# A change to a kernel

A Trainium2 kernel in raw Bass. Each change is traced through the code before it is run; then its result is given, and at the end why.

## The inputs

From the reference program:

~~~python
D_MODEL = 1024
BATCH = 1
SEQ = 512
DEPTH = 1
CHUNK = 64
EPS = 1e-6
SSM_WIDTH = 512
SSM_GROUP = 16
SSM_GROUPS = SSM_WIDTH // SSM_GROUP
SSM_STATE = 64
DT_MIN = 1e-3
DT_MAX = 1e-1
ATT_HEADS = 8
HEAD_DIM = 128
ATT_WIDTH = ATT_HEADS * HEAD_DIM
Q_BLOCK = 128
N_BRANCHES = 2
IN_SPLITS = (
    SSM_WIDTH,
    SSM_WIDTH + ATT_WIDTH,
    SSM_WIDTH + 2 * ATT_WIDTH,
    SSM_WIDTH + 3 * ATT_WIDTH,
    SSM_WIDTH + 3 * ATT_WIDTH + ATT_HEADS,
    SSM_WIDTH + 3 * ATT_WIDTH + ATT_HEADS + D_MODEL,
)
IN_COLS = SSM_WIDTH + 3 * ATT_WIDTH + ATT_HEADS + N_BRANCHES * D_MODEL
PEER_HEADS = 8
PEER_KEYS = 128
PEER_EXPERTS = PEER_KEYS * PEER_KEYS
PEER_QUERY = 256
PEER_HALF = PEER_QUERY // 2
PEER_TOPK = 16
TOKEN_BLOCK = 128
DEPTH_2 = 2
ROPE_THETA = 10000.0
NORM_EPS = 1e-6
A_HEADS = 8
A_NOPE = 64
A_ROPE = 32
A_KV_RANK = 128
A_V_DIM = 64
A_SCALE = (A_NOPE + A_ROPE) ** -0.5
IDX_HEADS = 8
IDX_DIM = 64
TOPK_MAX = 256
B_HEADS = 4
B_QK_DIM = 64
C_HEADS = 16
def setup_inputs(seed=0):
    out = dict(first_inputs(seed))
    for name, value in second_inputs(seed + 1).items():
        if name != "x":
            out[name + "_2"] = value
    return out
def setup_inputs(seed=0):
    import zlib
    import numpy as np
    out = dict(_drawn_inputs(seed))
    spreads = {}
    factors = {'mix_norm_g': 4.815,
     'ssm_a_re': 64.0,
     'ssm_a_im': 3.64,
     'ssm_log_step': 3.778,
     'ssm_b_re': 4.8,
     'ssm_b_im': 4.864,
     'ssm_c_re': 4.852,
     'ssm_c_im': 4.911,
     'q_norm_g': 8.0,
     'k_norm_g': 8.0,
     'ffn_norm_g': 6.378,
     'norm_mix_2': 4.899,
     'norm_ffn_2': 5.333,
     'norm_final_2': 8.112,
     'ev_kv_gain_2': 8.0,
     'ev_lambda_2': 4.304,
     'ev_subln_2': 22.32,
     'od_cmp_pe_2': 12.622}
    for name, (base, spread) in spreads.items():
        noise = np.random.default_rng([zlib.crc32(name.encode()), seed]).standard_normal(out[name].shape)
        drawn = base * np.exp(spread * noise) if base else spread * noise
        out[name] = __import__('jax').numpy.asarray(drawn.astype(out[name].dtype))
    for name, factor in factors.items():
        out[name] = (out[name] * factor).astype(out[name].dtype)
    return out
~~~

## The kernel

This version passes the check below. Parts that the changes do not touch are left out, as marked.

~~~python
import math
from collections import namedtuple
from contextlib import ExitStack, nullcontext
import numpy as np
import concourse.bass as bass
from concourse import mybir
F32 = mybir.dt.float32
BF16 = mybir.dt.bfloat16
F32R = mybir.dt.float32r
U32 = mybir.dt.uint32
ALU = mybir.AluOpType
ACT = mybir.ActivationFunctionType
AX = mybir.AxisListType
P = 128
T = 512
# ... lines 16 to 21 left out
SSM_W, SSM_H, SSM_G, SSM_S = 512, 16, 32, 64
PAIRS = SSM_G // 2
SSM_T = SSM_W // P
FOX_H = 8
PEER_H, PEER_K, TOPK = 8, 128, 16
SLOTS = PEER_H * TOPK
DSA_H, DSA_SEL = 8, T // 4
# ... lines 29 to 50 left out
    def __init__(self, eng, tally, turn=None, per=0, tick=None):
        self.eng, self.tally, self.turn, self.per, self.tick = eng, tally, turn, per, tick
# ... lines 53 to 91 left out
        self.nc, self.ctx, self.ins = nc, ctx, ins
# ... lines 93 to 103 left out
        self.ps = ctx.enter_context(nc.psum_tensor("ps", [P, 8, T], F32))
# ... lines 105 to 112 left out
    def sbuf(self, ctx, name, shape, dt=F32, at_line=False):
        self.names += 1
        gap = -self.used % LINE if at_line else 0
        if gap:
            ctx.enter_context(self.nc.sbuf_tensor(f"gap_{self.names}", [P, gap // 4], F32))
        size = math.prod(shape[1:]) * (2 if dt == BF16 else 4)
        self.used += gap + -(-size // 32) * 32
        return ctx.enter_context(self.nc.sbuf_tensor(f"{name}_{self.names}", shape, dt))
# ... lines 121 to 129 left out
        self.core, self.used = core, core.used
# ... lines 131 to 139 left out
        self.core.used = self.used
    def sbuf(self, name, shape, dt=F32, at_line=False):
        return self.core.sbuf(self.memory, name, shape, dt, at_line)
# ... lines 143 to 145 left out
class Norm:
    def __init__(self, c, ctx, gain, dest, rstd=None, squares=None):
        self.c, self.gain, self.dest = c, gain, dest
# ... lines 149 to 160 left out
    def sum(self, pe):
        for k in range(KD):
            pe.wait_ge(self.squared, k + 1)
            mm = self.c.nc.tensor.matmul(self.c.ps[:, 7, :], self.c.ones[:, :], self.squared_x[:, k, :], start=(k == 0), stop=(k == KD - 1))
        mm.then_inc(self.summed, 1)
        spin(self.c, 6, 30)
        pe.wait_ge(self.rooted, 1)
# ... lines 168 to 194 left out
    def __init__(self, c, ctx, gain, tiles, plain=None):
# ... lines 196 to 238 left out
class Late:
    def __init__(self, c, ctx, wide=True, rows=False):
# ... lines 241 to 243 left out
    def sum(self, pe):
        c = self.c
        if self.rows:
            for t in range(TT):
                mm = c.nc.tensor.matmul(c.ps[:, 6, t:t + 1], c.sum_squares[:, t * P:(t + 1) * P], c.ones[:, 0:1], start=True, stop=True)
            mm.then_inc(self.summed, 1)
        if self.wide:
            c.nc.tensor.matmul(c.ps[:, 7, :], c.ones[:, :], c.sum_squares[:, :], start=True, stop=True).then_inc(self.summed, 1)
# ... lines 252 to 269 left out
class Weights:
    def __init__(self, turns, per_turn, source, kt=KD, parts=1, can_split=2):
        self.turns, self.per_turn, self.source, self.parts = turns, per_turn, source, parts
# ... lines 273 to 280 left out
    def halves(self, c, b):
        of, at = (c.w_halves, b) if b < 2 else (c.more_halves, b - 2)
# ... lines 283 to 300 left out
    def __init__(self, c, ahead, n, pieces=1):
# ... lines 302 to 305 left out
        self.made = 0
# ... lines 307 to 371 left out
def projection(c, ctx, w, evacuate, rhs=None, ahead=None, whole=None, before={}, after={}, norm=None, between={}, unrolled=(), alternate=False,
# ... lines 373 to 376 left out
    turns, per_turn, parts = w.turns, w.per_turn, w.parts
    mm_done, bank_free, high, low = (ctx.sem(n) for n in ("mm_done", "bank_free", "high", "low"))
# ... lines 379 to 390 left out
    def turn_loop(eng, body, first=0, last=turns):
# ... lines 392 to 430 left out
    def gpsimd(pool):
        if "pool" in before:
            before["pool"](pool)
        def body(i, first=0):
            for b in range(first, per_turn):
                pool.wait_ge(high, i * per_turn + (b + 1))
                high_of, low_of, raw = w.flat(c, b)
# ... lines 438 to 447 left out
    def tensor(pe):
# ... lines 449 to 455 left out
        def body(i):
            for b in range(per_turn):
                part, bank = b % parts, first_bank + b // parts + (per_turn // parts * (i % 2) if alternate else 0)
# ... lines 459 to 462 left out
                for k in range(w.kt[b]):
# ... lines 464 to 468 left out
                    if wait_x is not None and isinstance(i, int) and i == 0:
# ... lines 470 to 491 left out
    def scalar(act):
        if behind is not None:
            act.sem_inc(mm_done, per_turn)
        def split(i, b):
# ... lines 496 to 499 left out
            high_of, _, raw = w.flat(c, b)
            high_half(nc, high_of, raw).then_inc(high, 1)
# ... lines 502 to 582 left out
def columns(w, turns, per_turn, col0=0):
# ... lines 584 to 590 left out
def project_copy(c, w, dest, ahead=None, before={}, after={}, norm=None, between={}, **more):
    nc = c.nc
    def act(eng, i, wait_tile, bank_free, split):
        for b in range(w.per_turn):
            wait_tile(b)
            nc.scalar.activation(tile_of(dest, i, w.per_turn, b), c.ps[:, b, :], ACT.Copy).then_inc(bank_free, 1)
            split(b)
    project(c, w, {"act": act}, ahead=ahead, before=before, after=after, norm=norm, between=between, **more)
def project_scaled(c, w, dest, ahead=None, before={}):
    nc = c.nc
    assert w.turns == 1
    with c.stage() as ctx:
        copied, scaled = ctx.sem("copied"), ctx.sem("scaled")
        def act(eng, i, wait_tile, bank_free, split):
            for b in range(w.per_turn):
                wait_tile(b)
                nc.scalar.activation(dest[:, b, :], c.ps[:, b, :], ACT.Copy).then_inc(copied, 1)
# ... lines 608 to 610 left out
        def scale(pool):
            for b in range(w.per_turn):
                pool.wait_ge(copied, b + 1)
                nc.gpsimd.tensor_tensor(dest[:, b, :], dest[:, b, :], c.rstd[:, :], ALU.mult).then_inc(scaled, 1)
            pool.wait_ge(scaled, w.per_turn)
        project(c, w, {"act": act}, ahead=ahead, before=before, after={"pool": scale}, ctx=ctx, tail=(6, 30))
def project_add(c, w, dest, rhs, whole=None, ahead=None, before={}, next_gain=None, plain=None, first=None, ctx=None, ready=None, first_bank=0):
# ... lines 618 to 644 left out
        how.update(rhs=rhs, ahead=ahead, whole=whole, unrolled=unrolled if alternate or first is None else "all", alternate=alternate)
# ... lines 646 to 649 left out
def project_swiglu(c, ctx, w, dest, ahead):
# ... lines 651 to 653 left out
    scaled, gated, rescaled, made, dest_high, dest_low = (ctx.sem(n) for n in ("scaled", "gated", "rescaled", "made", "dest_high", "dest_low"))
    def act(eng, i, wait_tile, bank_free, split):
        for j in range(2):
            eng.wait_ge(scaled, i * 2 + (j + 1))
            nc.scalar.activation(gate[:, j, :], gate[:, j, :], ACT.Silu).then_inc(gated, 1)
            split(2 * j)
            eng.wait_ge(made, i * 2 + (j + 1))
            high_half(nc, tile_of(dest.high, i, 2, j), gate[:, j, :]).then_inc(dest_high, 1)
            split(2 * j + 1)
    def dve(eng, i, wait_tile, bank_free):
        v = nc.vector
        for j in range(2):
            wait_tile(2 * j)
            eng.wait_ge(dest_low, i * 2 + (j + 1))
            v.tensor_tensor(gate[:, j, :], c.rstd[:, :], c.ps[:, 2 * j, :], ALU.mult).then_inc(scaled, 1)
# ... lines 669 to 673 left out
            v.tensor_tensor(gate[:, j, :], gate[:, j, :], c.ps[:, 2 * j + 1, :], ALU.mult).then_inc(made, 1)
            eng.wait_ge(made, i * 2 + (j + 1))
            eng.sem_inc(bank_free, 1)
            eng.wait_ge(dest_high, i * 2 + (j + 1))
            low_half(v, tile_of(dest.low, i, 2, j), gate[:, j, :], tile_of(dest.high, i, 2, j)).then_inc(dest_low, 1)
    def invert(dve):
        dve.sem_inc(dest_low, 2)
        late.invert(dve)
        late.wait(dve)
    def ready(pe, b, x):
# ... lines 684 to 721 stand in the diff
        if first is None:
            project(c, w, {"act": act, "pe": pe, "dve": dve}, ctx=ctx, **how)
        else:
            project_both(c, first, projection(c, ctx, w, {"act": act, "pe": pe, "dve": dve}, behind=first, own_halves=True, **how))
ROWS_N = 256
class RowWeights:
    per_turn = 2
    def __init__(self, w, outputs, buffers=None, first=ROWS_N):
        self.split, self.split_at, self.can_split = 0, 0, 1
        self.view = w.rearrange("(k p) n -> p k n", p=P)
# ... lines 732 to 742 left out
        for col, n, dest, func in pieces:
# ... lines 744 to 747 left out
            self.chunks[-1].append((at, col, n, dest, func))
# ... lines 749 to 753 left out
    def columns(self, j):
        return sum(n for _, _, n, _, _ in self.chunks[j])
# ... lines 756 to 785 left out
def project_rows(c, w, beside={}, ahead=None, late=None, added=None):
# ... lines 787 to 792 left out
    ctx = c.stage()
    high, low, mm_done, copied, part_copied = (ctx.sem(n) for n in ("rows_high", "rows_low", "rows_done", "rows_copied", "rows_part_copied"))
    w.copied = copied
# ... lines 796 to 800 left out
    with nc.Block() as block:
# ... lines 802 to 850 left out
        def _(act):
# ... lines 852 to 872 left out
            for j in range(n_chunks):
                for t in range(TT):
                    act.wait_ge(mm_done, TT * j + t + 1)
                    for x, (at, _, n, (name, to), func) in enumerate(w.chunks[j][:w.used[j]]):
                        dest, found = w.buffers[name][:, t, to:to + n], c.ps[:, t, at:at + n]
# ... lines 878 to 899 left out
def ffn_weights(w_gate, w_up, w_down):
# ... lines 901 to 904 left out
    def part(i, b):
# ... lines 906 to 908 left out
def ffn(c, weights, next_gain, ahead=None, plain=None):
# ... lines 910 to 912 left out
        first, ready = project_swiglu(c, ctx, w_gate_up, a, w_down)
        project_add(c, w_down, c.xT, a, ahead=ahead, next_gain=next_gain, plain=plain, first=first, ctx=ctx, ready=ready, first_bank=4)
def store_normed(c, gained, out):
    nc = c.nc
    with c.stage() as ctx:
        rows = ctx.sbuf("rows", [P, TT, D])
        late = Late(c, ctx, wide=False, rows=True)
        transposed, copied, stored = ctx.sem("transposed"), [ctx.sem(f"copied{h}") for h in range(2)], ctx.sem("stored")
        out_rows = out[0].rearrange("(t p) d -> p t d", p=P)
        bank = lambda t, h: (2 * t + h) % 6
        with nc.Block() as block:
# ... lines 924 to 934 left out
            def _(act):
                late.root(act)
                late.wait(act)
                for t in range(TT):
                    act.wait_ge(transposed, 2 * t + 1)
                    nc.scalar.activation(rows[:, t, 0:T], c.ps[:, bank(t, 0), :], ACT.Identity, scale=c.rstd_rows[:, t:t + 1]).then_inc(copied[0], 1)
# ... lines 941 to 954 left out
def attention(c, turns, units, scale, staging, sinks, lag=3, whole=None):
# ... lines 956 to 965 left out
    with c.stage() as ctx:
# ... lines 967 to 973 left out
        scaled = ctx.sem("scaled")
# ... lines 975 to 985 left out
        def moved(eng, i, u, t):
# ... lines 987 to 1141 left out
def paired_attention(c, pairs, beside=None, spare=None):
# ... lines 1143 to 1160 left out
    with c.stage() as ctx:
# ... lines 1162 to 1166 left out
        turned, moved_act, moved_dve, weighed, o_read = (ctx.sem(x) for x in ("turned", "moved_act", "moved_dve", "weighed", "o_read"))
        def wait_moved(eng, last, engine=None):
# ... lines 1169 to 1181 left out
        with nc.Block() as block:
# ... lines 1183 to 1263 left out
            def _(pool):
                for s, (p, t) in enumerate(steps):
                    for a in range(2):
                        if not on_dve(t, a):
                            pool.wait_ge(summed if mixed else inverted, s + 1)
                            of = probs[s % p_bufs][:, a, 0:width[t]]
                            nc.gpsimd.tensor_scalar(of, of, inverse[:, s % p_bufs, a:a + 1], None, ALU.mult).then_inc(normed_pool, 1)
            @block.vector
            def _(dve):
                v = nc.vector
                def normalise(s):
# ... lines 1275 to 1286 left out
                    if on_dve(t, 1):
                        dve.wait_ge(inverted, s + 1)
                        of = probs[n][:, 1, 0:width[t]]
# ... lines 1290 to 1425 left out
        self.zed, self.exped, self.logged, self.ready, self.summed, self.copied, self.cum_low, self.moved = (
            ctx.sem(n) for n in ("zed", "exped", "logged", "ready", "summed", "copied", "cum_low", "moved"))
# ... lines 1428 to 1438 left out
        self.c.nc.scalar.activation(e, e, ACT.Exp, scale=-1.0).then_inc(self.exped, 1)
# ... lines 1440 to 1464 left out
SPANS = T // PH
# ... lines 1466 to 1476 left out
        self.S = [ctx.sbuf(n, [P, PAIRS, SPANS]) for n in ("s_re", "s_im")]
# ... lines 1478 to 1485 left out
def ssm(c, A, w_u, w_qk, ahead, qkT, ygT, y_dram):
    with c.stage() as ctx:
        tables = SsmTables(ctx, ygT)
        entry(c, A, tables, w_u, w_qk, qkT)
        scan(c, tables, w_qk, ahead, qkT, ygT, y_dram)
class EntryNorm:
    def __init__(self, c, ctx, gain, rows, scaled, squares):
        self.c, self.gain, self.rows, self.scaled = c, gain, rows, scaled
# ... lines 1494 to 1497 left out
        self.gain_in, self.squared, self.rooted, self.inverted, self.scaled_act, self.scaled_dve, self.turned, self.high, self.low = (
            ctx.sem(n) for n in ("gain_in", "squared", "rooted", "inverted", "scaled_act", "scaled_dve", "turned", "x_high", "x_low"))
# ... lines 1500 to 1517 left out
    def sum(self, pe):
        self.turn_given(pe)
        pe.wait_ge(self.masks_set, 2)
        spin(self.c, 7, 16)
        pe.wait_ge(self.scaled_act, 2)
        pe.wait_ge(self.scaled_dve, 2)
        for k in range(KD):
            if k >= 4:
                pe.wait_ge(self.low, k - 3)
            for t in range(TT):
                tr = self.c.nc.tensor.transpose(self.c.ps[:, 4 + k % 4, t * P:(t + 1) * P], self.scaled[:, t, k * P:(k + 1) * P], self.c.ident[:, :])
            tr.then_inc(self.turned, 1)
# ... lines 1530 to 1548 left out
def entry(c, A, tb, w_u, w_qk, room):
    nc = c.nc
    with c.stage() as ctx:
# ... lines 1552 to 1557 left out
        rows, scaled = (room[:, at:at + KD, :].rearrange("p (t two) n -> p t (two n)", two=2) for at in (0, KD))
        norm = EntryNorm(c, ctx, A["mix_norm_g"][0], rows, scaled, tb.product[:, 0:KD, :].rearrange("p q n -> p (q n)"))
        consts_in, param_in, rows_in, c_in, ones_set, masks_set, mag_set, angle, trig, half_set, reached, turned, moved, u_out = (
# ... lines 1561 to 1749 left out
        filled, moved, kernel_done, kernel_out, carried, swept, cleared, diagonal, banded, y_done, y_out, y_saved = (
            ctx.sem(n) for n in ("filled", "moved", "kernel_done", "kernel_out", "carried", "swept", "cleared", "diagonal", "banded", "y_done", "y_out", "y_saved"))
# ... lines 1752 to 1873 left out
        project_copy(c, w_qk, qkT, ahead, ctx=ctx, ahead_by_dve=True, tail=(6, 12), before={"sp": load_u, "dve": sweeps}, after={"sp": lambda sp: sp.wait_ge(y_saved, 16 * 4)},
                     between={1: {"pe": fill, "act": move}, 4: {"act": band}, 6: {"pe": outputs, "act": gelus}})
# ... lines 1876 to 1881 left out
        part = ctx.sbuf("part", [P, 2, T])
# ... lines 1883 to 1926 left out
        first = projection(c, ctx, w_merge, {"act": act, "dve": dve, "pe": yg_ready}, [c.h, c.h, yg, yg], w_out, before={"pe": start, "act": yg_high_half, "dve": yg_low_half},
                           after={"dve": lambda eng: eng.wait_ge(mixed_low, KD)})
        project_add(c, w_out, c.xT, mixed_halves, ahead=ahead, first=first, ctx=ctx, ready=ready, first_bank=4)
# ... lines 1930 to 1973 left out
    per_turn = 4
# ... lines 1975 to 2002 left out
class Opening:
    gathers, values = 2, 2
# ... lines 2005 to 2018 left out
class AddRows:
# ... lines 2020 to 2023 left out
        self.turned, self.added, self.squared, self.summed, self.high, self.low = (ctx.sem(n) for n in ("turned", "added", "squared", "summed", "x_high", "x_low"))
        self.rooted, self.inverted, self.spread, self.copied = (ctx.sem(n) for n in ("rstd_rooted", "rstd_inverted", "rstd_spread", "rstd_copied"))
# ... lines 2026 to 2034 left out
    def wait_tile(self, pe, k):
        pe.wait_ge(self.low, k + 1)
# ... lines 2037 to 2049 left out
    def dve(self, dve):
# ... lines 2051 to 2061 left out
        total, of = c.sum_squares[:, :], self.squares
# ... lines 2063 to 2094 left out
HC = 2 * PEER_H
def peer_scores(c, w_query, gain, sub_keys, route, room, ahead):
    nc = c.nc
    per_turn = w_query.per_turn
    with c.stage() as ctx:
# ... lines 2100 to 2103 left out
        keys_in, turned, moved, copied, scored, scores_out, searched = (
# ... lines 2105 to 2107 left out
        quarters = HC // 4
# ... lines 2109 to 2169 left out
CAND_AT = [sum(CAND_ROWS[:i]) for i in range(TOPK)]
CANDS = sum(CAND_ROWS)
CAND_RUNS = [(0, 1), (1, 2), (2, 3), (3, 4), (4, 5), (5, 8), (8, 16)]
class Route:
# ... lines 2174 to 2188 left out
        self.both = ctx.sbuf("both", [P, 3, SLOTS], U32)
        self.at_f = ctx.sbuf("at_f", [P, 2, SLOTS])
        self.key_no = ctx.sbuf("key_no", [P, 2, SLOTS])
        self.tables = ctx.sbuf("tables", [P, 3, TOPK])
        self.keys = ctx.sbuf("keys", [P, PEER_K])
        self.total = ctx.sbuf("total", [P, PEER_H])
        self.tables_in, self.less, self.exped, self.routed = (ctx.sem(n) for n in ("tables_in", "less", "exped", "routed"))
# ... lines 2196 to 2211 left out
    def pairs(self, step, t):
        v = self.c.nc.vector
        pair = self.of_tile(self.top, t)
        for first, last in CAND_RUNS:
            n = CAND_ROWS[first]
            wide = [P, PEER_H, last - first, n]
            to = self.sums[:, :, CAND_AT[first]:CAND_AT[first] + (last - first) * n].rearrange("p h (i j) -> p h i j", j=n)
# ... lines 2219 to 2264 left out
def peer_gates(c, w_early, route, halves, h_row, opening):
# ... lines 2266 to 2281 left out
    with c.stage() as ctx:
# ... lines 2283 to 2292 left out
        keys_set, turned, moved, first_pool, first_dve, second_made, summed, copied = (
# ... lines 2294 to 2508 left out
def peer_experts(c, uT, uv, route, h_row, ring, room, opening, next_gain, ahead):
# ... lines 2510 to 2520 left out
        ahead = [x for x in (b + 2, b + 3) if late(x)]
# ... lines 2522 to 2527 left out
    with c.stage() as ctx:
# ... lines 2529 to 2543 left out
        idx_set, dotted, acted, scaled, used, zeroed, finished, act_read, dve_read, last_sum = (
            ctx.sem(n) for n in ("idx_set", "dotted", "acted", "scaled", "used", "zeroed", "finished", "act_read", "dve_read", "last_sum"))
# ... lines 2546 to 2553 left out
        with nc.Block() as block:
# ... lines 2555 to 2645 left out
            def _(act):
# ... lines 2647 to 2672 left out
                nc.scalar.activation(result[:, 0, :], c.ps[:, 0:2, :].rearrange("p b n -> p (b n)"), ACT.Copy).then_inc(act_read, 1)
# ... lines 2674 to 2676 left out
                nc.scalar.activation(result[:, 2, 0:T], c.ps[:, 4, :], ACT.Copy).then_inc(act_read, 1)
                act.wait_ge(act_read, 2)
            @block.vector
            def _(dve):
# ... lines 2681 to 2686 left out
                def step(r, b, more):
# ... lines 2688 to 2707 left out
                    v.tensor_tensor(weights[:, s:s + 1], acts[:, s:s + 1], route.gates[:, bass.ds(r * PER + b, 1)], ALU.mult).then_inc(scaled, 1)
# ... lines 2709 to 2711 left out
                    dve.wait_ge(scaled, r * PER + (b + 1))
# ... lines 2713 to 2724 left out
def tile_norm(c, ctx, buf, first, tiles, gain, factor, work):
# ... lines 2726 to 2733 left out
    def act_part(act):
        for b in range(tiles):
            act.wait_ge(summed, b + 1)
            nc.scalar.activation(work[:, b, :], c.ps[:, 4 + b, :], ACT.Sqrt, bias=c.eps[:, 0:1], scale=1.0 / P).then_inc(rooted, 1)
# ... lines 2738 to 2745 left out
        step(nc.vector.tensor_scalar(gains[:, :], gains[:, :], factor, None, ALU.mult))
        for b in range(tiles):
            dve.wait_ge(rooted, b + 1)
            nc.vector.reciprocal(work[:, b, :], work[:, b, :]).then_inc(inverted, 1)
        for b in range(tiles):
            dve.wait_ge(inverted, b + 1)
            tile = buf[:, first + b, :]
            nc.vector.scalar_tensor_tensor(tile, tile, gains[:, 0:1], work[:, b, :], ALU.mult, ALU.mult).then_inc(normed, 1)
        dve.wait_ge(normed, tiles)
    return {"sp": sp_part, "act_first": act_first, "act": act_part, "pe": pe_part, "dve": dve_part}
# ... lines 2756 to 2772 stand in the diff
    view = w.rearrange("(k p) n -> p k n", p=P)
    return [((slice(None), slice(None), slice(r * n, (r + 1) * n)), view[:, :, col:col + n]) for r in range(P // n)]
LAM_INIT = 0.8 - 0.6
A_SCALE = (64 + 32) ** -0.5
EV = dict(nope=0, rope=512, ckv=768, krope=896, iq=928, ik=1440, iw=1504, qb=1512, kb=2024, vb=2536)
def even_weights(A):
    w_in = A["ev_w_in"][0]
    view = w_in.rearrange("(k p) n -> p k n", p=P)
    def in_pieces(col, n):
        wide = P // n
        return [((slice(None), slice(None), slice(x * wide, (x + 1) * wide)), view[:, :, col + x * wide:col + (x + 1) * wide]) for x in range(n)]
# ... lines 2784 to 2787 left out
    rows = RowWeights(w_in, [(EV["vb"], T, 2, ACT.Copy), (EV["ckv"], P, 0, ACT.Copy), (EV["iw"], DSA_H, 1, ACT.Copy)])
    return dict(rows=rows, qk=columns(w_in, 2, 4, EV["qb"]), shared=Weights(2, 4, shared), nope=columns(w_in, 1, 4, EV["nope"]),
                out=columns(A["ev_w_out"][0], 2, 4))
def even_mix(c, A, w, ahead, oT):
    nc = c.nc
    w_in = A["ev_w_in"][0]
    with c.stage() as ctx:
        vb = ctx.sbuf("vb", [P, TT, T])
        rope = RopeTables(c, ctx, (64, 32))
        tables = rope.of
# ... lines 2798 to 2801 left out
        values = ctx.sbuf("values", [P, TT, DSA_H * 64])
        with c.stage() as choosing:
# ... lines 2804 to 2811 left out
            up = KeysAndValues(c, choosing, A["ev_w_uk"][0], A["ev_w_uv"][0], keysT, knT, values)
            with c.stage() as scoring:
                w["rows"].buffers = [ckv, iw, vb]
                with c.stage() as norming:
                    added = AddRows(c, norming, by_rows(oT), [score[:, t, :] for t in range(TT)] + [knT[:, t, :] for t in range(TT)])
                    project_rows(c, w["rows"], {"sp": lambda sp: (rope.load(sp), lam.load(sp), up.load(sp)), "pe": added.widen, "dve": lambda dve: rope.scale(dve, added)}, w["shared"],
                                 added, added)
                iqT = oT[:, 0:DSA_H // 2, :]
                latents_before, latents_after = latents(c, scoring, A["ev_kv_gain"][0], ckv, keysT)
                dests = [ikT[:, :], krope[:, :], qrT[:, 0, :], qrT[:, 1, :]] + [iqT[:, b, :] for b in range(4)]
                angles = [tables[64], tables[32], tables[32], tables[32]] + [tables[64]] * 4
                scales = [1.0, 1.0, A_SCALE, A_SCALE] + [1.0] * 4
                given = latents_before["dve"]
# ... lines 2825 to 2831 stand in the diff
                work = norming.sbuf("work", [P, DIFF_H, T])
                subln = tile_norm(c, norming, oT, 4, DIFF_H, A["ev_subln"][0], 1.0 - LAM_INIT, work)
                given = subln["dve"]
                subln["dve"] = lambda dve: (search(dve, 0, 2), given(dve), search(dve, 2, None))
                project_scaled(c, w["nope"], qnT, w["out"], before=subln)
        def pair(j):
            half = lambda b: slice(64 * b, 64 * b + 64)
            rows = lambda b: slice(32 * (2 * (j % 2) + b), 32 * (2 * (j % 2) + b) + 32)
            return dict(scores=lambda b: [(qnT[half(b), j, :], knT[half(b), j, :]), (qrT[rows(b), j // 2, :], krope[rows(b), :])],
                        mask=lambda t: add_mask[:, t, 0:P * (t + 1)], v=lambda b, x: values[:, x, (2 * j + b) * 64:(2 * j + b) * 64 + 64], gate=None,
                        out=lambda b: c.ps[half(b), 7, :], first=True, last=True, sink=oT[:, j, :])
# ... lines 2843 to 2848 left out
        self.lam, self.both, self.dots = (ctx.sbuf(n, shape) for n, shape in (("lam", [P, 4, 64]), ("both", [P, 2, 64]), ("dots", [P, 2])))
# ... lines 2850 to 2866 left out
class KeysAndValues:
    def __init__(self, c, ctx, w_uk, w_uv, keysT, knT, values):
        self.c, self.given, self.keysT, self.knT, self.values = c, (w_uk, w_uv), keysT, knT, values
        self.w_uk, self.w_ukT = (values[:, t, :].rearrange("p (j n) -> p j n", n=P) for t in range(2))
        self.w_uv = values[:, TT - 1, :].rearrange("p (h d) -> p h d", d=64)
        self.up_in, self.turned, self.moved, self.made, self.copied = (ctx.sem(n) for n in ("up_in", "up_turned", "up_moved", "made", "copied"))
# ... lines 2873 to 2876 left out
    def pe(self, pe, part):
        c, mm = self.c, self.c.nc.tensor.matmul
        if part == 0:
# ... lines 2880 to 2882 left out
            tr.then_inc(self.turned, 1)
        elif part == 1:
            pe.wait_ge(self.moved, 1)
            for j in range(4):
                for two in range(2):
                    r = slice(64 * two, 64 * two + 64)
                    made = mm(c.ps[r, self.banks[j], :], self.w_ukT[:, j, r], self.keysT[:, :], start=True, stop=True)
                made.then_inc(self.made, 1)
        else:
            for t in range(TT):
                pe.wait_ge(self.copied, t + 1)
                mm(c.ps[:, self.banks[t], :], self.keysT[:, t * P:(t + 1) * P], self.w_uv[:, :, :].rearrange("p h d -> p (h d)"), start=True, stop=True).then_inc(self.made, 1)
    def act(self, act, part):
        c, copy = self.c, self.c.nc.scalar.activation
        if part == 0:
            act.wait_ge(self.turned, 1)
            copy(self.w_ukT[:, :, :], c.ps[:, 4, :].rearrange("p (j c) -> p j c", j=4), ACT.Copy).then_inc(self.moved, 1)
        elif part == 1:
            for j in range(4):
                act.wait_ge(self.made, j + 1)
                copy(self.knT[:, j, :], c.ps[:, self.banks[j], :], ACT.Copy, scale=A_SCALE).then_inc(self.copied, 1)
        else:
            for t in range(TT):
                act.wait_ge(self.made, 4 + t + 1)
                copy(self.values[:, t, :], c.ps[:, self.banks[t], :], ACT.Copy).then_inc(self.copied, 1)
            act.wait_ge(self.copied, 4 + TT)
def differential(c, w, rope64, vb, oT, lam, score, best, left, add_mask, index):
# ... lines 2910 to 2912 left out
    with c.stage() as ctx:
# ... lines 2914 to 2925 left out
        def beside(dve, s):
# ... lines 2927 to 2940 left out
def latents(c, ctx, gain, ckv, keysT):
# ... lines 2942 to 2945 left out
    gain_in, squared, averaged, inverted, rooted, normed, banks_read, turned, copied = (
        ctx.sem(n) for n in ("gain_in", "squared", "averaged", "inverted", "rooted", "normed", "banks_read", "turned", "copied"))
# ... lines 2948 to 2964 left out
    def turn(pe):
# ... lines 2966 to 2969 left out
        tr.then_inc(turned, 1)
    def copy(act):
        act.sem_inc(banks_read, 1)
        act.wait_ge(turned, 1)
        nc.scalar.activation(keysT[:, :], c.ps[:, 0, :], ACT.Copy).then_inc(copied, 1)
        act.wait_ge(copied, 1)
    return {"sp": sp_part, "act_first": act_first, "act": act_part, "dve": dve_part}, {"pe": turn, "act": copy}
def index_scores(c, ctx, iqT, ikT, iw, score, best, left, up, relus):
# ... lines 2978 to 2982 left out
    made, rectified, summed = ctx.sem("made"), ctx.sem("rectified"), ctx.sem("summed")
    steps = [(t, h) for t in range(1, TT) for h in range(IH)]
    def tensor(pe):
        for n, (t, h) in enumerate(steps):
# ... lines 2987 to 2989 left out
            nc.tensor.matmul(c.ps[:, n % 4, 0:width[t]], iqT[r, h // 2, t * P:(t + 1) * P], ikT[r, 0:width[t]],
                             start=True, stop=True).then_inc(made, 1)
# ... lines 2992 to 2994 left out
    def scalar(act):
        for n, (t, h) in enumerate(steps):
            if n >= 1 and steps[n - 1][1] == IH // 2 + 1:
                up.act(act, t - 1)
            act.wait_ge(made, n + 1)
            if n >= 4:
                act.wait_ge(summed, n - 3)
            nc.scalar.activation(relus[:, n % 4, 0:width[t]], c.ps[:, n % 4, 0:width[t]], ACT.Relu, scale=64 ** -0.5).then_inc(rectified, 1)
    def vector(dve):
# ... lines 3004 to 3006 left out
        for n, (t, h) in enumerate(steps):
# ... lines 3008 to 3014 left out
            if h == IH - 1:
                dve.wait_ge(summed, n + 1)
                last = score[:, t, t * P:(t + 1) * P]
# ... lines 3018 to 3023 left out
def take_best(c, step, score, best, left, tiles, n):
    v = c.nc.vector
    of = [(t, best[:, t, :], left[t], left[t] if n else score[:, t, 0:P * (t + 1)]) for t in tiles]
    for t, eight, after, before in of:
        step.mark(v.max(eight, before))
    step.wait()
    for t, eight, after, before in of:
# ... lines 3031 to 3060 left out
def odd_mix(c, A, w, ahead):
    nc = c.nc
    w_in = A["od_w_in"][0]
    with c.stage() as ctx:
        oT = ctx.sbuf("oT", [P, KD, T])
        with c.stage() as mixing:
# ... lines 3067 to 3073 left out
            def projections(load, vcT, after):
                with c.stage() as inner:
# ... lines 3076 to 3080 left out
                    dests = [qT[:, n, :] for n in range(KD)] + [kT[:, n, :] for n in range(6)] + [vcT[:, n, :] for n in range(2)]
# ... lines 3082 to 3095 left out
def compressed(c, A, w, qT, kT, order, pcT, vcr, key_tokens, projections):
# ... lines 3097 to 3100 left out
    with c.stage() as ctx:
# ... lines 3102 to 3137 left out
        padded, made, biased, hid, spread_done, k_made, k_done, v_made, v_done, pe_turned, pe_moved = (
            ctx.sem(n) for n in ("padded", "made", "biased", "hid", "spread_done", "k_made", "k_done", "v_made", "v_done", "pe_turned", "pe_moved"))
        scored, topped, less, exped, shared, weighed, turned, copied = (
            ctx.sem(n) for n in ("scored", "topped", "less", "exped", "shared", "weighed", "turned", "copied"))
        made_bank, score_bank, turn_bank = (4, 6), (2, 3, 5, 7), (4, 6, 0, 2)
        full = [P, NSA_H, NP]
        with nc.Block() as block:
# ... lines 3145 to 3165 left out
            def _(pe):
# ... lines 3167 to 3170 left out
                for z in range(2):
# ... lines 3172 to 3177 left out
                    mm.then_inc(made, 1)
# ... lines 3179 to 3193 left out
                for t in range(TT):
# ... lines 3195 to 3197 left out
                    tr.then_inc(turned, 1)
                    spin(c, score_bank[1], 4)
            @block.scalar
            def _(act):
                copy_tokens(act, value_tokens, vcT, 1, 1)
                for z in range(2):
# ... lines 3204 to 3208 left out
                    nc.scalar.activation(tokens[z][:, 4, 0:2 * PAIRS_L:2], c.ps[:, 1, z * PAIRS_L:(z + 1) * PAIRS_L], ACT.Copy).then_inc(pe_moved, 1)
# ... lines 3210 to 3212 left out
                for z in range(2):
                    act.wait_ge(made, z + 1)
                    nc.scalar.activation(pe_bias[:, z:z + 1], c.ps[:, made_bank[z], 4 * CMP_N:4 * CMP_N + 1], ACT.Copy).then_inc(biased, 1)
# ... lines 3216 to 3220 left out
                for b in range(2):
                    nc.scalar.activation(kc_pairs[half(b), :, b, :], c.ps[half(b), 0, 0:2 * NP].rearrange("p (i n) -> p i n", i=2), ACT.Copy).then_inc(k_done, 1)
# ... lines 3223 to 3226 left out
                nc.scalar.activation(vcr[:, :, :], c.ps[:, 1, 0:P].rearrange("p (i d) -> p i d", i=2), ACT.Copy).then_inc(v_done, 1)
                for t in range(TT):
                    act.wait_ge(turned, t + 1)
                    nc.scalar.activation(pcT[:, :, t * P:(t + 1) * P], c.ps[:, turn_bank[t], :].rearrange("p (m q) -> p m q", m=4), ACT.Copy).then_inc(copied, 1)
# ... lines 3231 to 3261 left out
def nsa_attention(c, qT, kT, vs, vw, order, pcT, vcr, oT):
    TILES = NSA_HPG
    def pair(i, j, kind):
        half = lambda b: slice(64 * b, 64 * b + 64)
        tile = TILES * i + j
        made = dict(scores=lambda b: [(qT[half(b), tile, :], kT[half(b), i + 2 + 2 * kind, :])], mask=None,
                    v=lambda b, x: (vs, vw)[kind][:, x, i * P + 64 * b:i * P + 64 * b + 64],
                    gate=lambda t: order[:, t, 1 + kind, 2 * tile:2 * tile + 2],
                    out=lambda b: c.ps[half(b), 7, :], first=kind == 0, last=kind == 1, sink=oT[:, tile, :] if kind else None)
        if kind == 0:
            rows = lambda b: slice(32 * (2 * (j % 2) + b), 32 * (2 * (j % 2) + b) + 32)
            made["add"] = lambda b: (vcr[rows(b), i, :], pcT[rows(b), 2 * i + j // 2, :])
        return made
# ... lines 3275 to 3279 left out
def constants():
    row, token = np.arange(P), np.arange(T)
    made = {
        "c_ident": np.eye(P),
        "c_causal": np.where(row[None] <= row[:, None], 0.0, NEG),
        "c_minus_tri": np.where(row[:, None] <= token[None], -1.0, 0.0),
        "c_cands": np.tile(np.stack([CAND_AT, PEER_K * np.diff(CAND_AT, prepend=0), np.arange(TOPK)]), (P, 1, 1)),
        "c_keys": np.tile(np.arange(PEER_K), (P, 1)),
    }
    for dim in (32, 64):
        rates = (10000.0 ** (-np.arange(0, dim, 2) / dim)).astype(np.float32)
# ... lines 3291 to 3296 stand in the diff
            swap[r - dim // 2 if second else r + dim // 2, r] = 1.0 if second else -1.0
        made[f"c_swap{dim}"] = swap
    block = np.arange(CMP_N + 1)
    query = np.arange(TT)[None, :, None] * P + row[:, None, None]
    seen = (block * CMP_STRIDE + CMP_LEN - 1 <= query) & (block < CMP_N)
    made["c_cmp_add"], made["c_cmp_seen"] = np.where(seen, 0.0, NEG), seen
    return {name: table.astype(np.float32) for name, table in made.items()}
def build(nc, ins, out):
    with ExitStack() as ctx:
# ... lines 3306 to 3318 left out
def kernel(**inputs):
# ... lines 3320 to 3324 left out
    arrays["peer_uv"] = np.concatenate([np.asarray(inputs["peer_u"])[0], np.asarray(inputs["peer_v"])[0]], axis=1)
    arrays["peer_uT"] = np.asarray(inputs["peer_u"])[0].reshape(CHUNKS, P, KD, P).transpose(0, 3, 2, 1).reshape(CHUNKS, P, D)
    arrays.update(constants())
    arrays = {name: np.ascontiguousarray(a) for name, a in arrays.items()}
# ... lines 3329 to 3334 left out
~~~

## The check

Each version is built for the chip and then run in the instruction-level simulator with its race detector on. The run must end, and the outputs must be finite and agree with the reference within bounds. A version can fail by a data race, a semaphore race, a deadlock, NaN or inf, wrong values, a read of memory that it has not written, or a refusal by the build. The simulator fills memory that was never written with NaN and refuses most reads of bytes that still belong to an earlier tile.

## Change 1, to the kernel above

~~~diff
--- before.py
+++ after.py
@@ -684,38 +684,47 @@
         pe.wait_ge(dest_low, 2 + x + 1)
     return projection(c, ctx, w, {"act": act, "dve": dve}, ahead=ahead, before={"act": late.root, "dve": invert}, between={1: {}}, behind_tile={(0, 0): late.sum},
                       after={"dve": lambda eng: eng.wait_ge(dest_low, 2 * w.turns + 2)}), ready
-def project_rope(c, w, tables, scales, dest, ahead=None, before={}, after={}, beside=None, unturned=None, first=None):
+def project_rope(c, w, tables, scales, dest, ahead=None, before={}, after={}, beside=None, unturned=None, first=None, dims=None):
     nc = c.nc
     per_turn = w.per_turn
     with c.stage() as ctx:
-        raw = ctx.sbuf("raw", [P, per_turn, T])
-        part = ctx.sbuf("part", [P, 2, T])
+        moved = ctx.sbuf("moved", [P, per_turn, T])
         copied, swapped, scaled = ctx.sem("copied"), ctx.sem("swapped"), ctx.sem("scaled")
         table = tables if callable(tables) else lambda i, b: tables[b]
         turned = lambda i, b: unturned is None or i * per_turn + b < unturned
+        by_pe = lambda i, b: dims is not None and dims[i * per_turn + b] != 64
+        swaps_before = lambda i, b: sum(by_pe(0, x) for x in range(i * per_turn + b)) if dims is not None else 0
+        quarters = [(slice(32 * q, 32 * q + 32), slice(32 * (q ^ 1), 32 * (q ^ 1) + 32)) for q in range(4)]
         def act(eng, i, wait_tile, bank_free, split):
             for b in range(per_turn):
                 wait_tile(b)
                 if turned(i, b):
-                    nc.scalar.activation(raw[:, b, :], c.ps[:, b, :], ACT.Copy).then_inc(copied, 1)
+                    if by_pe(i, b):
+                        nc.scalar.activation(moved[:, b, :], c.ps[:, b, :], ACT.Copy).then_inc(copied, 1)
                 split(b)
         def pe(eng, i, b, bank_free):
-            if not turned(i, b):
+            if not turned(i, b) or not by_pe(i, b):
                 return
-            eng.wait_ge(copied, i * per_turn + (b + 1))
-            nc.tensor.matmul(c.ps[:, 4 + b, :], table(i, b)[0][:, :], raw[:, b, :], start=True, stop=True).then_inc(swapped, 1)
+            eng.wait_ge(copied, swaps_before(i, b) + 1)
+            nc.tensor.matmul(c.ps[:, 4 + b, :], table(i, b)[2][:, :], moved[:, b, :], start=True, stop=True).then_inc(swapped, 1)
         def dve(eng, i, wait_tile, bank_free):
             for b in range(per_turn):
+                wait_tile(b)
                 if not turned(i, b):
-                    wait_tile(b)
                     nc.vector.tensor_tensor(dest(i, b), c.ps[:, b, :], c.rstd[:, :], ALU.mult).then_inc(bank_free, 1)
                     continue
                 scale = scales(i, b) if callable(scales) else scales[b]
-                eng.wait_ge(swapped, i * per_turn + (b + 1))
-                nc.vector.scalar_tensor_tensor(dest(i, b), c.ps[:, b, :], scale, table(i, b)[1][:, :], ALU.mult, ALU.mult).then_inc(scaled, 1)
-                nc.vector.scalar_tensor_tensor(part[:, b % 2, :], c.ps[:, 4 + b, :], scale, table(i, b)[2][:, :], ALU.mult, ALU.mult).then_inc(scaled, 1)
+                nc.vector.scalar_tensor_tensor(dest(i, b), c.ps[:, b, :], scale, table(i, b)[0][:, :], ALU.mult, ALU.mult).then_inc(scaled, 1)
+                if by_pe(i, b):
+                    eng.wait_ge(swapped, swaps_before(i, b) + 1)
+                    nc.vector.scalar_tensor_tensor(moved[:, b, :], c.ps[:, 4 + b, :], scale, table(i, b)[1][:, :], ALU.mult, ALU.mult).then_inc(scaled, 1)
+                else:
+                    for to, of in quarters:
+                        of_rows = scale if isinstance(scale, float) else scale[to, :]
+                        last = nc.vector.scalar_tensor_tensor(moved[to, b, :], c.ps[of, b, :], of_rows, table(i, b)[1][to, :], ALU.mult, ALU.mult)
+                    last.then_inc(scaled, 1)
                 eng.wait_ge(scaled, i * (2 * per_turn) + (2 * b + 2))
-                nc.vector.tensor_tensor(dest(i, b), dest(i, b), part[:, b % 2, :], ALU.add).then_inc(bank_free, 1)
+                nc.vector.tensor_tensor(dest(i, b), dest(i, b), moved[:, b, :], ALU.add).then_inc(bank_free, 1)
                 if beside is not None:
                     beside(eng, i * per_turn + b)
         how = dict(ahead=ahead, before=before, after=after, unrolled=("all" if unturned is not None else () if beside is None else ("dve",)))
@@ -2756,17 +2765,17 @@
 class RopeTables:
     def __init__(self, c, ctx, dims):
         self.c, self.dims = c, dims
-        self.of = {dim: (ctx.sbuf("swap", [P, P]), ctx.sbuf("cos", [P, T]), ctx.sbuf("sin", [P, T])) for dim in dims}
+        self.of = {dim: (ctx.sbuf("cos", [P, T]), ctx.sbuf("sin", [P, T]), *([ctx.sbuf("swap", [P, P])] if dim != 64 else [])) for dim in dims}
         self.tables_in, self.scaled = ctx.sem("tables_in"), ctx.sem("tables_scaled")
     def load(self, sp):
         for dim in self.dims:
-            for table, name in zip(self.of[dim], ("swap", "cos", "sin")):
+            for table, name in zip(self.of[dim], ("cos", "sin", "swap")):
                 sp.dma_start(table[:, :], self.c.ins[f"c_{name}{dim}"]).then_inc(self.tables_in, 16)
     def scale(self, dve, late):
-        dve.wait_ge(self.tables_in, 48 * len(self.dims))
+        dve.wait_ge(self.tables_in, 16 * sum(len(tables) for tables in self.of.values()))
         late.wait_wide(dve)
         for dim in self.dims:
-            for table in self.of[dim][1:]:
+            for table in self.of[dim][0:2]:
                 self.c.nc.vector.tensor_tensor(table[:, :], table[:, :], self.c.rstd[:, :], ALU.mult).then_inc(self.scaled, 1)
         dve.wait_ge(self.scaled, 2 * len(self.dims))
 def repeated(w, col, n):
@@ -2825,7 +2834,7 @@
                 latents_before["dve"] = lambda dve: (lam.dve(dve), given(dve))
                 latents_before["act_zero"] = lam.act
                 project_rope(c, w["shared"], lambda i, b: angles[4 * i + b], lambda i, b: scales[4 * i + b], lambda i, b: dests[4 * i + b], w["qk"],
-                             latents_before, latents_after, unturned=len(dests))
+                             latents_before, latents_after, unturned=len(dests), dims=[64 if of is tables[64] else 32 for of in angles])
             search = differential(c, w, tables[64], vb, oT, lam, score, best, left, add_mask, lambda ctx: index_scores(c, ctx, iqT, ikT, iw, score, best, left, up, oT[:, 4:8, :]))
             qnT = oT[:, 0:DSA_H // 2, :]
             with c.stage() as norming:
@@ -3291,6 +3300,9 @@
         angles = (token.astype(np.float32)[:, None] * rates[None]).T
         made[f"c_cos{dim}"] = np.tile(np.cos(angles), (P // dim * 2, 1))
         made[f"c_sin{dim}"] = np.tile(np.sin(angles), (P // dim * 2, 1))
+        if dim == 64:
+            made["c_sin64"] *= np.where(row % dim < dim // 2, -1.0, 1.0)[:, None]
+            continue
         swap = np.zeros((P, P))
         for r in range(P):
             second = r % dim >= dim // 2
~~~

### Trace

1. Hunks in order.
- `project_rope` head: new `dims`; `raw` and `part` give way to one `moved` [P, per_turn, T]; new `by_pe`, `swaps_before`, `quarters`.
- `act`/`pe`: the copy into `moved` and the swap matmul into bank `4 + b` run only where `by_pe`; `copied` is waited at `swaps_before + 1`; the swap table is index 2.
- `dve`: `wait_tile(b)` for every tile; cos is index 0, sin index 1; 64-wide tiles get four 32-partition ops from `c.ps[of, b, :]` into `moved[to, b, :]`; the add reads `moved`.
- `RopeTables`: order cos, sin, swap; no swap for 64; `tables_in` total and scaled slice follow.
- `even_mix` call: passes `dims`.
- `constants`: `c_sin64` gets a sign per row; `c_swap64` is dropped.

2. Counts in the `even_mix` call. `dims` = [64, 32, 32, 32, 64, 64, 64, 64], `per_turn` 4, two turns, `unturned` 8, so all engines are unrolled and `i` is an int.
`swaps_before` sums `by_pe(0, x)`, that is `dims[x] != 64`, over earlier tiles. Tiles 1, 2, 3 give 0, 1, 2, so the waits on `copied` and `swapped` are 1, 2, 3. ACT and PE each increment three times, so every wait is met by one increment.
`scaled` still gains two per turned tile, since only `last` of the four quarter ops increments. The wait is `8i + 2b + 2`: 2 at tile 0, 8 at tile 3, 10 at tile 4, 16 at tile 7. These match.
`tables_in`: `dims (64, 32)` load 2 + 3 tables, and 16 × 5 = 80 is the new total. `[0:2]` scales cos and sin, four increments against `2 * len(self.dims)` = 4.
With `dims` None, `by_pe` short-circuits to False, so a loop-variable `i` never indexes a list. The remaining callers are left out; their tables are `rope64` and, by the 64-row `half` slices, 64-wide heads.

3. Do the values agree? The old swap has `swap[r - dim/2, r] = 1` for second-half rows and `swap[r + dim/2, r] = -1` for first-half rows. The matmul thus gave row r as −x[r+32] for rows 0–31 and +x[r−32] for rows 32–63.
The quarters are (to 0–31, of 32–63), (32–63, 0–31), (64–95, 96–127), (96–127, 64–95). The sign table is −1 where `row % 64 < 32`, read at `[to, :]`. Row 5 becomes −sin·x[37] and row 37 becomes +sin·x[5], as before.
The tile of `np.sin(angles)` is 32 rows × `P // 64 * 2` = 4, giving 128 rows, and the sign column broadcasts over T. `scale[to, :]` follows the destination row; whether any tensor scale differs between paired rows depends on callers left out, and the old code also scaled after the swap, by destination row. The arithmetic is unchanged.

4. Are the quarter operands legal? Each op has one PSUM tensor input starting at `of`, an SBUF input, output and possible pointer scalar all starting at `to`. The Trainium skill, "VectorE: DVE Perf Modes", states that the back end compares the start partitions of the SBUF inputs, pointer scalar included; these are equal here. Its hang clause needs two SBUF tensor inputs in different quadrants, and the add has both at partition 0. One PSUM input per op is kept, and all starts are 0, 32, 64 or 96. Whether a PSUM input may start in another quadrant than the output, the Trainium skill does not say outright; its held model tracks read and write quadrants separately. This stays a residual doubt about the build.

5. Does bank b see two engines at once on the `by_pe` tiles? For tile 1, ACT runs `wait_tile(1)` and then `nc.scalar.activation(moved[:, b, :], c.ps[:, b, :], ACT.Copy)`. DVE runs `wait_tile(1)` and then `scalar_tensor_tensor(dest(i, b), c.ps[:, b, :], scale, table(i, b)[0]...)`.
In the old code `eng.wait_ge(swapped, ...)` stood above this cos multiply. `swapped` followed the matmul, which waited on `copied`, so DVE's read of bank b came after ACT's read had completed.
The change moves that wait below the cos multiply, inside `if by_pe(i, b):`. Of DVE's two PSUM reads for this tile, it now orders only the read of bank `4 + b`. Between `wait_tile(b)` and the DVE read of bank b no wait on `copied` or `swapped` for this tile remains.
By hand: tile 0 is 64-wide, DVE only. At tile 1 both engines are released by the same projection tile, with `swapped` still 0. At tile 2 DVE has seen `swapped` ≥ 1, which covers only ACT's copy of bank 1. At tile 3 it has seen 2, covering bank 2. Banks 1, 2 and 3 are each read over all 128 partitions by ACT and DVE with nothing between them.
The Trainium skill, "PSUM — Partial Sum Buffer", states that two engines on one bank and quadrant collide even when both only read, that the error is raised, and that colliding readers get wrong data. The body of `wait_tile` is left out; it takes only `b` and served ACT in the old code before the copy. The printed lines leave these three read pairs unordered: a PSUM bank conflict.

6. Is bank b freed too early? On `by_pe` tiles `bank_free` comes from the add, after the waits on `swapped` and `scaled`, so ACT's copy is complete before PE refills the bank. On 64-wide tiles only DVE reads the bank, and the wait on `scaled` precedes the add. Closed by `eng.wait_ge(swapped, swaps_before(i, b) + 1)`.

7. The reuse of `moved`. For tile 1: ACT writes, PE reads after `copied` ≥ 1, DVE overwrites after `swapped` ≥ 1, which is attached to the reading matmul. The add reads after `scaled` ≥ 4. That chain is whole.
The four quarter ops write all 128 partitions before the add, so no unwritten byte is read. Only the fourth increments `scaled`; the PSUM page calls the VectorE queue strict FIFO, and the add waits on the last op. In turn 1, the quarter writes to `moved[:, b, :]` follow the turn-0 add through `bank_free`, the PE refill and `wait_tile(b)`. ACT never writes `moved` in turn 1. SBUF use falls by `part` and one swap table.

8. Weighing. Semaphore counts, table order and signs close. The quadrant shift of step 4 is a possible refusal and would come first, but no stated rule forbids it. The bank conflict of step 5 is in the program on every schedule, as a missing order between ACT and DVE on bank 1 in turn 0 of the `shared` projection. The forecast is that the race detector stops there; the uncertainty is whether it counts a read against a read.

Verdict before the run: it fails with a data race (chance of passing: 27 in 100).

### Result

The version failed with a data race.

~~~text
PsumBankConflict: PSUM bank conflict (core 0): Activation READ(ps) and the earlier DVE READ(ps) both use PSUM bank 1, partitions 0-31, and nothing orders them: the earlier instruction is DVE instruction #2359 and engine Activation is only synchronized with DVE instructions through #2348.
Prior Instruction I-12715 : DVE TensorScalarPtr wait:S[mm_done_390]>=6 out=[dt.float32@krope_335_set:[[512, 128], [1, 512]]] in=[dt.float32@ps_set+512:[[4096, 128], [1, 512]], 1, dt.float32@cos_329_set:[[512, 128], [1, 512]]] op0=AluOpType.mult reverse0=False op1=AluOpType.mult reverse1=False apply_transpose=False is_tensor_scalar_addr=False is_scalar_tensor_tensor=True is_tensor_tensor_scan=False negate_second_output=False  update:S[scaled_389]++1
Current Instruction I-12653 : ACT Activation wait:S[mm_done_390]>=6 out=[dt.float32@moved_386_set+512:[[2048, 128], [1, 512]]] in=[dt.float32@ps_set+512:[[4096, 128], [1, 512]], 0, 1, 0] func=ActivationFunctionType.Copy  update:S[copied_387]++1
~~~

## Trying a fix

Step 5 found this: I-12653 is the `copied` activation, I-12715 the cos multiply into `krope`. Both wait `mm_done_390` >= 6, then read bank 1 unordered. The multiply needs this tile's `swapped` wait before it, which also covers banks 2 and 3.

~~~diff
--- before.py
+++ after.py
@@ -715,7 +715,8 @@
                     continue
                 scale = scales(i, b) if callable(scales) else scales[b]
+                if by_pe(i, b):
+                    eng.wait_ge(swapped, swaps_before(i, b) + 1)
                 nc.vector.scalar_tensor_tensor(dest(i, b), c.ps[:, b, :], scale, table(i, b)[0][:, :], ALU.mult, ALU.mult).then_inc(scaled, 1)
                 if by_pe(i, b):
-                    eng.wait_ge(swapped, swaps_before(i, b) + 1)
                     nc.vector.scalar_tensor_tensor(moved[:, b, :], c.ps[:, 4 + b, :], scale, table(i, b)[1][:, :], ALU.mult, ALU.mult).then_inc(scaled, 1)
                 else:
~~~

The swap matmul waits on `copied` before it increments `swapped`, so each DVE read of banks 1 to 3 now follows the ACT read. All counts stay as they were, and neither ACT nor PE waits on the moved multiply, so no cycle arises. The remaining risk is a later fault that the conflict hid, in the quarter operations or in a left-out caller; this is judged smaller than the chance of passing. Chance of passing: 88 in 100.

The patched version passed the check.

The run confirms that the order closes the fault in the simulator; the patched version was not run on a chip. The patch cures it but adds more order than needed: the cos multiply now also follows the swap matmul, giving up that overlap. "needs this tile's `swapped` wait" is too strong, since a wait on `copied` there would do. "neither ACT nor PE waits on the moved multiply" holds only directly: `bank_free` from the later add gates the refill.

## Why change 1 failed

The rule is in the Trainium skill, "PSUM — Partial Sum Buffer": two engines on one bank and quadrant collide, reads against reads included. Before the change, `eng.wait_ge(swapped, i * per_turn + (b + 1))` stood above the first multiply of each turned tile and kept the two engines apart. By that page a chip raises the collision error and returns wrong data when the two reads overlap (not run).

The trace in hindsight. Step 5 decided it. It rested on the left-out body of `wait_tile`; the message shows the same `mm_done` wait on both instructions. Step 3 rested on left-out callers for tensor scales, and step 7 on FIFO order for the three quarter ops without an increment. The result settles step 8's doubt: a read against a read counts. Step 4's doubt is settled for the build and simulator, since the patched version keeps the quarter ops and passes; on a chip they are not run. Banks 2 and 3 are not named in the message; the patch covers them as well.

To carry over. When a wait is moved below a PSUM read, check whether it was the only chain that kept two engines apart on that bank and quadrant. Two readers on different engines released by the same matmul semaphore are not ordered with each other by that wait alone.
